# A change to a kernel

A Trainium2 kernel in raw Bass. Each change is traced through the code before it is run; then its result is given, and at the end why.

## The inputs

From the reference program:

~~~python
D_MODEL = 1024
BATCH = 1
SEQ = 256
DEPTH = 2
CHUNK = 64
Q_BLOCK = 128
EPS = 1e-6
FOX_HEAD_DIM = 64
FOX_WIDTH = D_MODEL // 4
FOX_HEADS = FOX_WIDTH // FOX_HEAD_DIM
HGRN_KEY_DIM = 128
HGRN_WIDTH = D_MODEL // 2
HGRN_HEADS = HGRN_WIDTH // 128
HGRN_VAL_DIM = HGRN_WIDTH // HGRN_HEADS
HGRN_FORGET_DIM = HGRN_HEADS * HGRN_KEY_DIM
S5_WIDTH = D_MODEL // 4
S5_GROUP = 16
S5_GROUPS = S5_WIDTH // S5_GROUP
S5_STATE = 64
MIX_WIDTH = FOX_WIDTH + HGRN_WIDTH + S5_WIDTH
D_FF = 2816
IN_SIZES = [FOX_WIDTH, FOX_WIDTH, FOX_WIDTH, FOX_HEADS,
            HGRN_FORGET_DIM, HGRN_FORGET_DIM, HGRN_WIDTH, HGRN_WIDTH,
            S5_WIDTH]
IN_WIDTH = sum(IN_SIZES)
IN_SPLITS = [int(v) for v in np.cumsum(IN_SIZES)[:-1]]
kernel_name = "hybrid_fox_hgrn2_s5_macaron"
~~~

The reference program's inputs, by name, type and shape:

~~~text
x: float32 [1, 256, 1024]
ffn1_norm: float32 [2, 1024]
ffn1_w_gate: float32 [2, 1024, 2816]
ffn1_w_up: float32 [2, 1024, 2816]
ffn1_w_down: float32 [2, 2816, 1024]
mix_norm: float32 [2, 1024]
w_in: float32 [2, 1024, 3076]
fox_f_bias: float32 [2, 4]
fox_q_gain: float32 [2, 64]
fox_k_gain: float32 [2, 64]
hgrn_lb: float32 [2, 512]
hgrn_o_gain: float32 [2, 512]
s5_lambda_re: float32 [2, 16, 64]
s5_lambda_im: float32 [2, 16, 64]
s5_log_step: float32 [2, 16]
s5_B_re: float32 [2, 16, 64, 16]
s5_B_im: float32 [2, 16, 64, 16]
s5_C_re: float32 [2, 16, 16, 64]
s5_C_im: float32 [2, 16, 16, 64]
s5_D: float32 [2, 256]
s5_glu_w: float32 [2, 256, 256]
s5_glu_b: float32 [2, 256]
w_out: float32 [2, 1024, 1024]
ffn2_norm: float32 [2, 1024]
ffn2_w_gate: float32 [2, 1024, 2816]
ffn2_w_up: float32 [2, 1024, 2816]
ffn2_w_down: float32 [2, 2816, 1024]
~~~

## The kernel

This version passes the check below. Parts that the changes do not touch are left out, as marked.

~~~python
from contextlib import ExitStack
import numpy as np
import concourse.bass as bass
from concourse import mybir
F32 = mybir.dt.float32
F32R = mybir.dt.float32r
U8 = mybir.dt.uint8
ALU = mybir.AluOpType
ACT = mybir.ActivationFunctionType
AX = mybir.AxisListType
P = 128
DEPTH = 2
T = 256
D = 1024
KT = D // P
FF = 2816
ITERS = FF // 256
FOX_HEADS, FOX_DIM = 4, 64
HEADS = 4
GROUPS, GROUP, STATE = 16, 16, 64
S5_TILES = GROUPS * STATE // P
CHUNK = 64
LAG = 4
NC = T // LAG
GATES = 64 + FOX_HEADS
EPS = 1e-6
FFN_UNITS = 3 * ITERS
IN_UNITS = 12
OUT_UNITS = 4
UNITS = 2 * FFN_UNITS + IN_UNITS + OUT_UNITS
SPLIT_UNITS = 2 * FFN_UNITS
QUARTERS = 4
IN_QUARTERS = QUARTERS * IN_UNITS
SLOTS = 8
RING = 3
AHEAD = 2
VISITS = UNITS // RING
COLS = {}
# ... lines 39 to 48 left out
NPAR = _at
LEVELS = [1, 2, 4, 8, 16, 32, 64]
NLEV = len(LEVELS)
NSTEP = NLEV + 2
KEY_ROWS = (4, 5, 0, 1)
TWO_PI = 2.0 * np.pi
PI_A = 6.28125
PI_B = float(np.float32(np.round((TWO_PI - PI_A) * 2.0 ** 22) / 2.0 ** 22))
PI_C = float(np.float32(TWO_PI - PI_A - PI_B))
ROUND = 1.5 * 2.0 ** 23
SCALARS = [-2.0, 1.0, 0.0]
class Steps:
    def __init__(self, engine, sem, layer, per_layer):
        self.engine, self.sem, self.base, self.per_layer, self.n = engine, sem, layer * per_layer, per_layer, 0
    def mark(self, instruction):
        self.n += 1
        return instruction.then_inc(self.sem, 1)
    def wait(self):
        if self.n:
            self.engine.wait_ge(self.sem, self.base + self.n)
    def close(self):
        assert self.n == self.per_layer, f"{self.n} steps in a layer, not {self.per_layer}"
DVE_STEPS = 67
POOL_STEPS = 70
def build(nc, xT, stream, params, gain0, consts, masks, out):
    ctx = ExitStack()
    with ctx:
        def sb(name, shape, dt=F32, where=ctx):
            return where.enter_context(nc.sbuf_tensor(name, shape, dt))
        def sem(name):
            return ctx.enter_context(nc.semaphore(name))
# ... lines 80 to 159 left out
        ps = ctx.enter_context(nc.psum_tensor("ps", [P, 8 * 512], F32))
        def bank(b, n=1):
            return ps[:, b * 512:(b + n) * 512]
        def out_bank(n):
            return bank((n + 2) % 4)
# ... lines 165 to 168 left out
        def scalar(value, shape):
            at = 5 * P + SCALARS.index(value)
            col = con[:, at:at + 1]
            for _ in shape[2:]:
                col = col.unsqueeze(1)
            return col.broadcast_to(shape)
        def by_tile(columns):
            return columns.rearrange("p (k c) -> p k c", c=FOX_HEADS)
        def at_rows(t, at):
            return t[:, :].rearrange("p (k c) -> p k c", c=GATES)[:, :, at:at + FOX_HEADS]
        def prm(name, a=0, n=None):
            at, size = COLS[name]
            return par[:, at + a:at + (size if n is None else a + n)]
# ... lines 182 to 208 left out
        x_ready = sem("x_ready")
        acc_done = sem("acc_done")
# ... lines 211 to 274 left out
        def _(sp):
            for q in range(QUARTERS):
                for s in range(2):
                    c = slice(q * 512, (q + 1) * 512)
                    sp.dma_start(raw[s][:, c], stream[s, :, c]).then_inc(first_loaded[q], 16)
            def load(n, slot):
                sp.dma_start(raw[slot][:, :], stream[bass.ds(n, 1), :, :].rearrange("o p c -> p (o c)")
                             ).then_inc(raw_loaded[slot], 16)
            def load_split(n, at, slot):
                sp.wait_ge(hi_written, n + 1)
                sp.wait_ge(lo_written, n + 1)
                load(at, slot)
            for l in range(DEPTH):
                def wait_in_split(n):
                    sp.wait_ge(in_lo_written, l * IN_QUARTERS + (n + 1) * QUARTERS)
                load_split(l * SPLIT_UNITS + 2, l * UNITS + 2, 2)
                with sp.Fori(1, ITERS) as i:
                    for p in range(RING):
                        load_split(l * SPLIT_UNITS + i * 3 + p, l * UNITS + i * 3 + p, p)
                for w in range(IN_UNITS):
                    if w < RING:
                        sp.wait_ge(hi_written, l * SPLIT_UNITS + FFN_UNITS + w + 1)
                        sp.wait_ge(lo_written, l * SPLIT_UNITS + FFN_UNITS + w + 1)
                    else:
                        wait_in_split(w - RING)
                    load(l * UNITS + FFN_UNITS + w, w % RING)
                for w in range(OUT_UNITS):
                    if w < RING:
                        wait_in_split(IN_UNITS - RING + w)
                    else:
                        sp.wait_ge(xs_ready, l + 1)
                    load(l * UNITS + FFN_UNITS + IN_UNITS + w, w)
                for p in range(RING):
                    sp.wait_ge(out_unit_done, l * OUT_UNITS + p + 1)
                    load(l * UNITS + FFN_UNITS + IN_UNITS + OUT_UNITS + p, p)
                with sp.Fori(1, ITERS) as i:
                    for p in range(RING):
                        load_split(l * SPLIT_UNITS + FFN_UNITS + i * 3 + p,
                                   l * UNITS + FFN_UNITS + IN_UNITS + OUT_UNITS + i * 3 + p, p)
                for p in range(AHEAD):
                    load_split((l + 1) * SPLIT_UNITS + p, (l + 1) * UNITS + p, p)
            for m in range(KT):
                sp.wait_ge(x_ready, 24 * (DEPTH - 1) + 16 + m + 1)
                sp.dma_start(out[:, m, :], x[:, m, :]).then_inc(out_stored, 16)
            sp.wait_ge(out_stored, 16 * KT)
        @block.gpsimd
        def _(pool):
            pool.memset(eps[:, :], EPS).then_inc(once, 1)
            pool.memset(tick[:, :], 0.0).then_inc(gu_read, 1)
            pool.memset(cos[:, :, 0:1], 1.0).then_inc(hi_written, RING)
            pool.memset(sin[:, :, 0:1], 0.0).then_inc(lo_written, RING)
            pool.memset(lbs[:, 7, :], 0.0).then_inc(units_done, RING)
# ... lines 327 to 331 left out
            pool.dma_start(mask[:, :], masks.rearrange("p j t -> p (j t)")).then_inc(consts_loaded, 16)
            def sum_squares(norm, first=False):
                for m in range(1, KT):
                    pool.wait_ge(sq_ready, norm * KT + m + 1)
                    if m == 1:
                        if not first:
                            pool.wait_ge(sums_done, norm)
                        a = sq[:, 0, :]
                    else:
                        pool.wait_ge(sumsq_added, norm * 7 + m - 1)
                        a = sumsq[:, :]
                    pool.tensor_tensor(sumsq[:, :], a, sq[:, m % 4, :], ALU.add).then_inc(sumsq_added, 1)
            sum_squares(0, first=True)
            for l in range(DEPTH):
                steps = Steps(pool, pool_step, l, POOL_STEPS)
                row = lambda i: rows[:, i, :]
                flat = [P, 2 * P]
                pool.wait_ge(s5_coef, l + 1)
# ... lines 350 to 403 left out
                for power in range(1, LAG):
# ... lines 405 to 414 left out
                    if power < LAG - 1:
                        steps.mark(last)
                    else:
                        last.then_inc(tables_ready, 1)
                pool.wait_ge(row_funs, l * 3 + 3)
# ... lines 420 to 428 left out
                for lag in reversed(range(LAG - 1)):
# ... lines 430 to 434 left out
                    steps.mark(pool.tensor_tensor(row(7), b_re, row(5), ALU.mult))
                    steps.wait()
                    pool.tensor_tensor(o_re, o_re, row(6), ALU.subtract)
                    last = pool.tensor_tensor(o_im, o_im, row(7), ALU.add)
                    if lag:
                        steps.mark(last)
                    else:
                        last.then_inc(tables_ready, 1)
                    b_re, b_im = o_re, o_im
                steps.close()
                sum_squares(l * 3 + 1)
                sum_squares(l * 3 + 2)
                sum_squares(l * 3 + 3)
        @block.scalar
        def _(e):
            def square(norm, m, first=False):
                if not first or m >= 4:
                    e.wait_ge(sumsq_added, norm * 7 + (m - 4 if m > 5 else 1 if m >= 4 else 0))
                e.activation(sq[:, m % 4, :], x[:, m, :], ACT.Square).then_inc(sq_ready, 1)
            def boundary(norm, hi_at, wait_x, gain):
                for m in range(KT):
                    wait_x(m)
                    if hi_at is None:
                        e.activation(h_hi[:, m, :], x[:, m, :], ACT.Copy, scale=gain[:, m:m + 1]
                                     ).then_inc(h_hi_ready, 1)
                    else:
                        e.activation(xg_hi[:, m, :], x[:, m, :], ACT.Copy, scale=gain[:, m:m + 1]
                                     ).then_inc(xg_hi_ready, 1)
                    square(norm, m)
            def split_hi(n, visit, slot):
                e.wait_ge(raw_loaded[slot], (visit + 1) * 16)
                e.wait_ge(units_done, n + 1)
                e.activation(hi[slot][:, :], raw[slot][:, :], ACT.Copy).then_inc(hi_written, 1)
            def ffn_start(n0, v0, norm, rstd_step):
                split_hi(n0 + 2, v0, 2)
                e.wait_ge(sums_done, norm + 1)
                e.activation(ln_ms[:, :], bank(3)[:, 0:T], ACT.Ln, scale=1.0 / D, bias=eps[:, :]
                             ).then_inc(rstd_steps, 1)
                e.wait_ge(rstd_steps, rstd_step)
                e.activation(rstd[:, :], ln_ms[:, :], ACT.Exp, scale=-0.5).then_inc(rstd_ready, 1)
                split_hi(n0 + 3, v0 + 1, 0)
            def ffn_steps(f, n0, v0, ahead, between=lambda: None, later=lambda: None):
                def gated(i, odd, after_silu=lambda: None, first=False):
                    e.wait_ge(gate_scaled, f * ITERS + i + 1)
                    e.activation(silu[:, :, :], gate[:, :, :], ACT.Silu).then_inc(silu_done, 1)
                    after_silu()
                    e.wait_ge(act_ready, f * ITERS + i + 1)
                    if not first:
                        e.wait_ge(units_done, n0 + i * 3 - 1 + RING)
                    e.activation(act_hi[odd][:, :, :], act[:, :, :], ACT.Copy).then_inc(act_hi_ready, 1)
                def split_three(i, first=False):
                    if not first:
                        split_hi(n0 + i * 3 + 5, v0 + i + 1, 2)
                    split_hi(n0 + i * 3 + 6, v0 + i + 2, 0)
                    split_hi(n0 + i * 3 + 7, v0 + i + 2, 1)
                gated(0, 0, first=True)
                split_hi(n0 + 4, v0 + 1, 1)
                split_hi(n0 + 5, v0 + 1, 2)
                split_three(0, first=True)
                gated(1, 1, first=True)
                split_three(1)
                between()
                gated(2, 0)
                split_three(2)
                later()
                gated(3, 1)
                split_three(3)
                with e.Fori(2, (ITERS - 3) // 2) as ii:
                    for odd in range(2):
                        gated(ii * 2 + odd, odd)
                        split_three(ii * 2 + odd)
                gated(ITERS - 3, 0)
                split_three(ITERS - 3)
                gated(ITERS - 2, 1)
                split_hi(n0 + FFN_UNITS - 1, v0 + ITERS - 1, 2)
                gated(ITERS - 1, 0, lambda: split_hi(n0 + FFN_UNITS, v0 + ITERS, 0) if ahead else None)
                if ahead:
                    split_hi(n0 + FFN_UNITS + 1, v0 + ITERS, 1)
            e.dma_start(g0[:, :], gain0).then_inc(x_loaded[0], 16)
            for q in range(QUARTERS):
                e.dma_start(x[:, 2 * q:2 * q + 2, :], xT[:, 2 * q:2 * q + 2, :]).then_inc(x_loaded[q], 16)
            e.wait_ge(once, 1)
            e.activation(ln_ms[:, 0:1], eps[:, :], ACT.Copy)
            for q in range(QUARTERS):
                e.wait_ge(x_loaded[q], 32 if q == 0 else 16)
                for m in (2 * q, 2 * q + 1):
                    e.activation(xg_hi[:, m, :], x[:, m, :], ACT.Copy, scale=g0[:, m:m + 1]
                                 ).then_inc(xg_hi_ready, 1)
                e.wait_ge(first_loaded[q], 32)
                for s in range(2):
                    c = slice(q * 512, (q + 1) * 512)
                    e.activation(hi[s][:, c], raw[s][:, c], ACT.Copy
                                 ).then_inc(first_hi if q < QUARTERS - 1 else hi_written, 1)
            for m in range(KT):
                square(0, m, first=True)
            e.wait_ge(consts_loaded, 32)
            for l in range(DEPTH):
                ffn_start(l * SPLIT_UNITS, l * VISITS, l * 3, l * 4 + 1)
                e.wait_ge(xg_lo_ready, l * 16 + 8)
                e.dma_start(par[:, :], params[l]
                            ).then_inc(par_loaded, 16)
                def parameters():
                    e.wait_ge(par_loaded, l * 16 + 16)
                    e.activation(rows[:, 7, :], prm("row_step"), ACT.Exp)
                    e.activation(s5s[:, 0, :], prm("log_step"), ACT.Exp).then_inc(s5_dt, 1)
                    e.wait_ge(s5_args, l * 2 + 1)
# ... lines 541 to 543 left out
                    e.activation(s5s[:, 4, :], s5s[:, 3, :], ACT.Sin).then_inc(s5_funs, 1)
                    e.activation(s5s[:, 5, :], s5s[:, 3, :], ACT.Sin, scale=0.5).then_inc(s5_funs, 1)
                    e.wait_ge(rows_cleared, 2)
                    for at in (0, 64):
                        last = e.activation(at_rows(forget_hi, at), by_tile(prm("w_forget")), ACT.Copy)
                    last.then_inc(forget_split, 1)
                def row_functions():
                    e.wait_ge(row_args, l + 1)
                    e.activation(rows[:, 0, :], rows[:, 0, :], ACT.Exp).then_inc(row_funs, 1)
                    e.activation(rows[:, 2, :], rows[:, 1, :], ACT.Sin).then_inc(row_funs, 1)
                    e.activation(rows[:, 3, :], rows[:, 1, :], ACT.Sin, scale=0.5).then_inc(row_funs, 1)
                ffn_steps(l * 2, l * SPLIT_UNITS, l * VISITS, False, parameters, row_functions)
                quarter = iter(range(IN_QUARTERS))
                def split_in(count):
                    for c in (next(quarter) for _ in range(count)):
                        n, part = c // QUARTERS, c % QUARTERS
                        if part == 0:
                            e.wait_ge(raw_loaded[n % RING], (l * VISITS + ITERS + n // RING + 1) * 16)
                        e.wait_ge(in_used, l * IN_QUARTERS + c + 1)
                        e.activation(in_hi[c % SLOTS][:, :], raw[n % RING][:, part * 512:(part + 1) * 512], ACT.Copy
                                     ).then_inc(in_hi_written, 1)
                split_in(4)
                def wait_x1(m):
                    e.wait_ge(x_ready, l * 24 + m + 1)
                boundary(l * 3 + 1, None, wait_x1, prm("gain_mix"))
                split_in(4)
                e.wait_ge(sums_done, l * 3 + 2)
                e.activation(ln_ms[:, :], bank(7)[:, 0:T], ACT.Ln, scale=1.0 / D, bias=eps[:, :]).then_inc(rstd_steps, 1)
                e.activation(rstd_tok[:, 2:4], bank(7)[:, T:T + 2], ACT.Ln, scale=1.0 / D, bias=eps[:, :]
                             ).then_inc(rstd_steps, 1)
                e.wait_ge(rstd_steps, l * 4 + 3)
                e.activation(rstd_tok[:, 0:2], rstd_tok[:, 2:4], ACT.Exp, scale=-0.5)
                e.activation(rstd[:, :], ln_ms[:, :], ACT.Exp, scale=-0.5).then_inc(rstd_ready, 1)
                e.wait_ge(lag_done, l + 1)
                e.activation(lag_out[:, :], bank(6)[:, 0:192], ACT.Copy).then_inc(lag_ready, 1)
# ... lines 579 to 584 left out
                e.wait_ge(af_abs, l + 1)
                e.activation(fl[:, 1, :], fl[:, 1, :], ACT.Exp, scale=-1.0).then_inc(af_exp, 1)
                e.wait_ge(af_exp, l + 1)
                e.activation(fl[:, 1, :], fl[:, 1, :], ACT.Ln, bias=ones[0:GATES, 0:1]).then_inc(af_ln, 1)
                split_in(4)
                def values(n, dst):
                    e.wait_ge(rstd_ready, l * 3 + 2)
                    e.wait_ge(in_used, l * IN_QUARTERS + (n + 1) * QUARTERS + SLOTS)
                    for t in range(2):
                        e.activation(dst(t), bank(4 + n % 2)[:, t * 256:(t + 1) * 256], ACT.Copy,
                                     scale=rstd_tok[:, t:t + 1]).then_inc(proj_act, 1)
                def fox_norm(w):
                    e.wait_ge(proj_dve, l * 9 + 6 + w)
                    e.activation(fsq[:, w, :], fqk[:, w, :, :].rearrange("p a t -> p (a t)"), ACT.Square
                                 ).then_inc(fsq_ready, 1)
                def fox_rms():
                    for w in range(2):
                        e.wait_ge(fsum_done, l * 2 + w + 1)
                        e.activation(fsq[:, w, :], bank(6 + w), ACT.Ln, scale=1.0 / FOX_DIM, bias=eps[:, :]
                                     ).then_inc(fln, 1)
                    for w in range(2):
                        e.wait_ge(fln, l * 2 + w + 1)
                        e.activation(fsq[:, w, :], fsq[:, w, :], ACT.Exp, scale=-0.5).then_inc(frn_ready, 1)
                def fox_exp(t):
                    e.wait_ge(max_ready, l * 2 + 2 - t)
                    for hd in range(FOX_HEADS):
                        part = sc[:, hd, 0:P] if t == 0 else sc[:, hd, P:384]
                        e.activation(part, part, ACT.Exp, bias=fst[:, 1, t * 4 + hd:t * 4 + hd + 1],
                                     accum_out=fst[:, 2, t * 4 + hd:t * 4 + hd + 1]).then_inc(exp_done, 1)
# ... lines 614 to 625 left out
                split_in(4)
                values(7, lambda t: v_b[:, t, 0:256])
                fox_rms()
                split_in(4)
                values(8, lambda t: v_b[:, t, 256:512])
                split_in(4)
                fox_exp(1)
                values(9, lambda t: fv[:, t, :])
                fox_exp(0)
                e.wait_ge(pt_done, l * 2 + 1)
# ... lines 636 to 642 left out
                e.wait_ge(osum_done, l + 1)
                e.activation(orn[:, :], bank(2, 2), ACT.Ln, scale=1.0 / P, bias=eps[:, :]).then_inc(oln, 1)
                e.wait_ge(oln, l + 1)
                e.activation(osq[:, :], orn[:, :], ACT.Exp, scale=-0.5).then_inc(orn_ready, 1)
                e.wait_ge(fo_done, l + 1)
                e.activation(fsq[:, 0, :], bank(4), ACT.Copy).then_inc(mix_fox, 1)
                e.wait_ge(proj_dve, l * 9 + 9)
                e.activation(bg[:, :, :], bg[:, :, :], ACT.Silu).then_inc(bg_ready, 1)
                split_hi(l * SPLIT_UNITS + FFN_UNITS, l * VISITS + 16, 0)
                split_hi(l * SPLIT_UNITS + FFN_UNITS + 1, l * VISITS + 16, 1)
                def wait_x2(m):
                    e.wait_ge(x_ready, l * 24 + 8 + m + 1)
                boundary(l * 3 + 2, l * 2 + 1, wait_x2, prm("gain_ffn2"))
                ffn_start(l * SPLIT_UNITS + FFN_UNITS, l * VISITS + 16, l * 3 + 2, l * 4 + 4)
                ffn_steps(l * 2 + 1, l * SPLIT_UNITS + FFN_UNITS, l * VISITS + 16, True)
                def wait_x3(m):
                    e.wait_ge(x_ready, l * 24 + 16 + m + 1)
                boundary(l * 3 + 3, l * 2 + 2, wait_x3, prm("gain_next"))
        @block.tensor
        def _(pe):
            def three(acc, w_hi, w_lo, a_hi, a_lo, start, stop):
                pe.matmul(acc, w_hi, a_hi, start=start, stop=False, skip_group_check=True)
                pe.matmul(acc, w_hi, a_lo, start=False, stop=False, skip_group_check=True)
                return pe.matmul(acc, w_lo, a_hi, start=False, stop=stop, skip_group_check=True)
            def down_acc(m):
                return bank(m // 2)[:, (m % 2) * T:(m % 2 + 1) * T]
            def row_sums(norm, tokens, b):
                pe.wait_ge(consts_loaded, 32)
                pe.wait_ge(sumsq_added, norm * 7 + 7)
                last = pe.matmul(bank(b)[:, 0:T], ones, sumsq[:, :], start=True, stop=True)
                if tokens:
                    for t in range(2):
                        last = pe.matmul(bank(b)[:, T + t:T + t + 1], sumsq[:, t * P:(t + 1) * P], ones[:, 0:1],
                                         start=True, stop=True, skip_group_check=True)
                last.then_inc(sums_done, 1)
            def ffn(f, n0, norm, begin):
                for k in range(KT):
                    pe.wait_ge(xg_lo_ready, f * KT + k + 1)
                    if k == 0:
                        pe.wait_ge(lo_written, begin)
                    if k == 6:
                        pe.wait_ge(lo_written, n0 + 2 + RING)
                    elif k % 2 == 0:
                        pe.wait_ge(first_lo, k + 2)
                    for m in range(2):
                        for s in range(2):
                            w = k * 256 + m * P
                            last = three(bank(4 + m)[:, s * T:(s + 1) * T], hi[s][:, w:w + P], lo[s][:, w:w + P],
                                         xg_hi[:, k, :], xg_lo[:, k, :], k == 0 and s == 0, k == KT - 1)
                last.then_inc(units_done, 2)
                row_sums(norm, False, 3)
                def gate_up(half, n, slot, b):
                    pe.wait_ge(lo_written, n + 1 + RING)
                    for m in range(2):
                        for k in range(KT):
                            w = k * 256 + m * P
                            last = three(bank(b + m)[:, half * T:(half + 1) * T], hi[slot][:, w:w + P],
                                         lo[slot][:, w:w + P], xg_hi[:, k, :], xg_lo[:, k, :],
                                         k == 0, k == KT - 1)
                    last.then_inc(units_done, 1)
                def step(i, g, first=False):
                    n = n0 + i * 3 + 2
                    pe.wait_ge(gu_read, f * ITERS + i + 1)
                    gate_up(0, n, 2, 4 + 2 * g)
                    gate_up(1, n + 1, 0, 4 + 2 * g)
                    pe.wait_ge(lo_written, n + 3 + RING)
                    pe.wait_ge(act_lo_ready, f * ITERS + i + 1)
                    for m in range(KT):
                        for k in range(2):
                            w = k * D + m * P
                            last = three(down_acc(m), hi[1][:, w:w + P], lo[1][:, w:w + P],
                                         act_hi[1 - g][:, k, :], act_lo[1 - g][:, k, :],
                                         first and m % 2 == 0 and k == 0, False)
                    last.then_inc(units_done, 1)
                step(0, 1, True)
                with pe.Fori(0, (ITERS - 3) // 2) as ii:
                    step(ii * 2 + 1, 0)
                    step(ii * 2 + 2, 1)
                step(ITERS - 2, 0)
                pe.wait_ge(lo_written, n0 + FFN_UNITS + RING)
                pe.wait_ge(act_lo_ready, f * ITERS + ITERS)
                for m in range(KT):
                    for k in range(2):
                        w = k * D + m * P
                        last = three(down_acc(m), hi[2][:, w:w + P], lo[2][:, w:w + P],
                                     act_hi[0][:, k, :], act_lo[0][:, k, :], False, k == 1)
                    if m % 2 == 1 and m < KT - 1:
                        last.then_inc(acc_done, 1)
                last.then_inc(units_done, 1)
            pe.wait_ge(zeros_set, 1)
            for _ in range(18):
                pe.matmul(bank(0), zero[:, 0:P], zero[:, :], start=True, stop=True, skip_group_check=True)
            for l in range(DEPTH):
                ffn(l * 2, l * SPLIT_UNITS, l * 3, l * (SPLIT_UNITS + 2) + RING)
                dve_units = [0, 1, 2, 3, 4, 5, 6, 10, 11]
                def quarter_ready(n, part):
                    pe.wait_ge(in_lo_written, l * IN_QUARTERS + n * QUARTERS + part + 1)
                def unit_ready(n):
                    if n - 2 in dve_units:
                        pe.wait_ge(proj_dve, l * 9 + dve_units.index(n - 2) + 1)
                    elif n >= 2:
                        pe.wait_ge(proj_act, l * 6 + (n - 2 - 7) * 2 + 2)
                def project(n, at_tile={}):
                    unit_ready(n)
                    b = bank(4 + n % 2)
                    for k in range(KT):
# ... lines 749 to 756 left out
                        for m in range(2):
                            last = three(b[:, m * T:(m + 1) * T], w_hi[:, w + m * P:w + m * P + P],
                                         w_lo[:, w + m * P:w + m * P + P], h_hi[:, k, :], h_lo[:, k, :],
                                         k == 0 and m == 0, k == KT - 1)
                        if k % 2 == 1:
                            last.then_inc(in_used, 1)
# ... lines 763 to 795 left out
                def lag_matrix():
                    pe.wait_ge(tables_ready, l * 2 + 2)
                    for h in range(2):
                        for part, name in enumerate(("bt_re", "bt_im")):
                            for q in range(4):
                                jj = q * 2 + h
                                last = pe.matmul(bank(6)[32 * q:32 * q + 32, h * 96:(h + 1) * 96],
                                                 prm(name, jj * 32, 32), c_out[:, part, jj, 0:3, :],
                                                 start=h == 0 and part == 0, stop=part == 1, skip_group_check=True)
                    last.then_inc(lag_done, 1)
# ... lines 806 to 828 left out
                def fox_sums(w):
                    pe.wait_ge(fsq_ready, l * 2 + w + 1)
                    if w == 0:
                        pe.wait_ge(y_ready, l + 1)
                    else:
                        pe.wait_ge(sg_ready, l + 1)
                    pe.matmul(bank(6 + w), halves, fsq[:, w, :], start=True, stop=True).then_inc(fsum_done, 1)
# ... lines 836 to 856 left out
                def s5_glu():
                    pe.wait_ge(z_ready, l + 1)
                    pe.wait_ge(af_abs, l + 1)
                    for m in range(2):
                        for k in range(2):
                            last = pe.matmul(bank(7)[:, m * T:(m + 1) * T], prm("glu_w", k * T + m * P, P),
                                             z[:, k, :], start=k == 0, stop=k == 1, skip_group_check=True)
                    last.then_inc(glu_done, 1)
                def fox_scores(t, first):
                    n, tok = (t + 1) * P, slice(t * P, (t + 1) * P)
                    dst = lambda hd: bank(6 + hd % 2)[:, hd // 2 * n:(hd // 2 + 1) * n]
# ... lines 868 to 878 left out
                    def sums(hd):
                        last = pe.matmul(dst(hd), fl[:, 3, tok], fl[:, KEY_ROWS[hd], 0:n], start=False, stop=True,
                                         skip_group_check=True)
                        if hd == FOX_HEADS - 1:
                            last.then_inc(sc_done, 1)
# ... lines 884 to 929 left out
                def hgrn_sums():
                    pe.wait_ge(osq_ready, l + 1)
                    for b in range(2):
                        last = pe.matmul(bank(2 + b), ones, osq[:, b * 512:(b + 1) * 512], start=True, stop=True)
                    last.then_inc(osum_done, 1)
                def forget():
                    pe.wait_ge(forget_ready, l + 1)
                    for k in range(KT):
                        last = three(bank(7)[0:GATES, 0:T], forget_hi[:, k * GATES:(k + 1) * GATES], forget_lo[:, k * GATES:(k + 1) * GATES],
                                     h_hi[:, k, :], h_lo[:, k, :], k == 0, k == KT - 1)
                    last.then_inc(af_done, 1)
# ... lines 941 to 959 left out
                def project_out(n, tiles, last_part):
                    for k in tiles:
# ... lines 962 to 967 left out
                        for m in range(2):
                            last = pe.matmul(out_bank(n)[:, m * T:(m + 1) * T],
                                             raw[n][:, k * 256 + m * P:k * 256 + m * P + P], a,
                                             start=k == 6 and m == 0, stop=last_part and k == tiles[-1],
                                             skip_group_check=True)
                    if last_part:
# ... lines 974 to 977 left out
                for n in range(2):
                    pe.wait_ge(raw_loaded[n], (l * VISITS + ITERS + 4 + 1) * 16)
                    project_out(n, (6, 7, 0, 1), False)
                pe.wait_ge(mix_hgrn, l + 1)
                for n in range(2):
                    project_out(n, (2, 3, 4, 5), True)
                pe.wait_ge(raw_loaded[2], (l * VISITS + ITERS + 4 + 1) * 16)
                project_out(2, (6, 7, 0, 1, 2, 3, 4, 5), True)
                pe.wait_ge(raw_loaded[3], (l + 1) * 16)
                project_out(3, (6, 7, 0, 1, 2, 3, 4, 5), True)
                ffn(l * 2 + 1, l * SPLIT_UNITS + FFN_UNITS, l * 3 + 2, l * SPLIT_UNITS + FFN_UNITS + 2 + RING)
        @block.vector
        def _(v):
            def acc(m):
                return bank(m // 2)[:, (m % 2) * T:(m % 2 + 1) * T]
            def split_lo(n, slot):
                v.wait_ge(hi_written, n + 1 + RING)
                v.tensor_tensor(lo[slot][:, :], raw[slot][:, :], hi[slot][:, :].bitcast(F32), ALU.subtract
                                ).then_inc(lo_written, 1)
            def rest_of_x(f, m, gain):
                if f is None:
                    v.wait_ge(h_hi_ready, l * KT + m + 1)
                    v.scalar_tensor_tensor(h_lo[:, m, :], x[:, m, :], gain[:, m:m + 1], h_hi[:, m, :].bitcast(F32),
                                           ALU.mult, ALU.subtract).then_inc(h_lo_ready, 1)
                    return
                v.wait_ge(xg_hi_ready, f * KT + m + 1)
                v.scalar_tensor_tensor(xg_lo[:, m, :], x[:, m, :], gain[:, m:m + 1], xg_hi[:, m, :].bitcast(F32),
                                       ALU.mult, ALU.subtract).then_inc(xg_lo_ready, 1)
            def boundary(wait_acc, scale, f, gain, acc=acc):
                for m in range(KT):
                    wait_acc(m)
                    v.scalar_tensor_tensor(x[:, m, :], acc(m), scale, x[:, m, :], ALU.mult, ALU.add
                                           ).then_inc(x_ready, 1)
                    if m >= 1:
                        rest_of_x(f, m - 1, gain)
                rest_of_x(f, KT - 1, gain)
            def gated(f, i, g, n_up, norm, after_act=lambda: None):
                both = bank(4 + 2 * g, 2).rearrange("p (m s t) -> p m s t", m=2, s=2)
                wide = rstd[:, :].unsqueeze(1).broadcast_to([P, 2, T])
                v.wait_ge(rstd_ready, norm + 1)
                v.wait_ge(units_done, n_up + 1 + RING)
                v.tensor_tensor(gate[:, :, :], both[:, :, 0, :], wide, ALU.mult).then_inc(gate_scaled, 1)
                v.tensor_tensor(up[:, :, :], both[:, :, 1, :], wide, ALU.mult).then_inc(gu_read, 1)
                v.wait_ge(silu_done, f * ITERS + i + 1)
                v.wait_ge(gu_read, f * ITERS + i + 2)
                v.tensor_tensor(act[:, :, :], silu[:, :, :], up[:, :, :], ALU.mult).then_inc(act_ready, 1)
                after_act()
                v.wait_ge(act_hi_ready, f * ITERS + i + 1)
                v.tensor_tensor(act_lo[g][:, :, :], act[:, :, :], act_hi[g][:, :, :].bitcast(F32), ALU.subtract
                                ).then_inc(act_lo_ready, 1)
            def ffn_steps(f, n0, norm, ahead, between=lambda: None, later=lambda: None):
                def split_three(i, first=False):
                    if not first:
                        split_lo(n0 + i * 3 + 5, 2)
                    split_lo(n0 + i * 3 + 6, 0)
                    split_lo(n0 + i * 3 + 7, 1)
                split_lo(n0 + 2, 2)
                split_lo(n0 + 3, 0)
                gated(f, 0, 0, n0, norm)
                split_lo(n0 + 4, 1)
                split_lo(n0 + 5, 2)
                split_three(0, first=True)
                gated(f, 1, 1, n0 + 3, norm)
                split_three(1)
                between()
                gated(f, 2, 0, n0 + 6, norm)
                split_three(2)
                later()
                with v.Fori(1, (ITERS - 3) // 2) as ii:
                    for g in (1, 0):
                        i = ii * 2 + 2 - g
                        gated(f, i, g, n0 + i * 3, norm)
                        split_three(i)
                gated(f, ITERS - 2, 1, n0 + 3 * (ITERS - 2), norm)
                split_lo(n0 + FFN_UNITS - 1, 2)
                gated(f, ITERS - 1, 0, n0 + 3 * (ITERS - 1), norm,
                      lambda: split_lo(n0 + FFN_UNITS, 0) if ahead else None)
                if ahead:
                    split_lo(n0 + FFN_UNITS + 1, 1)
# ... lines 1057 to 1059 left out
            for q in range(QUARTERS):
                for m in (2 * q, 2 * q + 1):
                    rest_of_x(0, m, g0)
                for s in range(2):
# ... lines 1064 to 1068 left out
                    v.tensor_tensor(lo[s][:, c], raw[s][:, c], hi[s][:, c].bitcast(F32), ALU.subtract
                                    ).then_inc(first_lo if q < QUARTERS - 1 else lo_written, 1)
            v.wait_ge(consts_loaded, 32)
            for l in range(DEPTH):
# ... lines 1073 to 1107 left out
                def coefficients():
# ... lines 1109 to 1150 left out
                    st.wait()
                    v.tensor_scalar(coef[:, 2, :], coef[:, 1, :], -1.0, None, ALU.mult).then_inc(s5_coef, 1)
                    v.wait_ge(forget_split, l + 1)
                    for at in (0, 64):
# ... lines 1155 to 1158 left out
                def wait_ffn1(m):
                    if m < KT - 2:
                        v.wait_ge(acc_done, l * 6 + m // 2 + 1)
                    else:
                        v.wait_ge(units_done, l * SPLIT_UNITS + FFN_UNITS + RING)
                quarter = iter(range(IN_QUARTERS))
                def split_in(count):
                    for c in (next(quarter) for _ in range(count)):
                        n, part = c // QUARTERS, c % QUARTERS
                        v.wait_ge(in_hi_written, l * IN_QUARTERS + c + 1)
                        v.tensor_tensor(in_lo[c % SLOTS][:, :], raw[n % RING][:, part * 512:(part + 1) * 512],
                                        in_hi[c % SLOTS][:, :].bitcast(F32), ALU.subtract
                                        ).then_inc(in_lo_written, 1)
                split_in(4)
                boundary(wait_ffn1, 0.5, None, prm("gain_mix"))
                wide = rstd[:, :].unsqueeze(1).broadcast_to([P, 2, T])
                def take_lags():
                    v.wait_ge(in_used, l * IN_QUARTERS + QUARTERS + SLOTS)
                    r = rstd[:, :].rearrange("p (c i) -> p i c", i=LAG)
                    for m in range(2):
                        last = v.tensor_tensor(u[:, m, :].rearrange("p (i c) -> p i c", i=LAG),
                                               bank(4)[:, m * T:(m + 1) * T].rearrange("p (c i) -> p i c", i=LAG), r,
                                               ALU.mult)
                    last.then_inc(proj_dve, 1)
                def take(n, dst):
                    v.wait_ge(in_used, l * IN_QUARTERS + (n + 1) * QUARTERS + SLOTS)
                    v.tensor_tensor(dst, bank(4 + n % 2).rearrange("p (m t) -> p m t", m=2), wide, ALU.mult
                                    ).then_inc(proj_dve, 1)
# ... lines 1187 to 1343 left out
                def fox_probabilities(t):
                    v.wait_ge(exp_done, l * 8 + 8 - 4 * t)
                    at, n = t * P, (t + 1) * P
                    st.mark(v.reciprocal(fst[:, 3, t * 4:t * 4 + 4], fst[:, 2, t * 4:t * 4 + 4]))
                    st.wait()
                    v.tensor_tensor(sc[:, :, at:at + n], sc[:, :, at:at + n],
                                    fst[:, 3, t * 4:t * 4 + 4].unsqueeze(2).broadcast_to([P, 4, n]), ALU.mult
                                    ).then_inc(p_ready, 1)
# ... lines 1352 to 1368 left out
                for hd in range(HEADS):
                    last = v.scalar_tensor_tensor(hgrn_out[:, hd, :], orn[:, hd * T:(hd + 1) * T], prm("o_gain", hd, 1),
                                                  bg[:, hd, :], ALU.mult, ALU.mult)
                last.then_inc(mix_hgrn, 1)
                st.close()
                split_lo(l * SPLIT_UNITS + FFN_UNITS, 0)
                split_lo(l * SPLIT_UNITS + FFN_UNITS + 1, 1)
                def wait_out(m):
                    if m % 2 == 0:
                        v.wait_ge(out_unit_done, l * OUT_UNITS + m // 2 + 1)
                boundary(wait_out, 1.0, l * 2 + 1, prm("gain_ffn2"),
                         lambda m: out_bank(m // 2)[:, (m % 2) * T:(m % 2 + 1) * T])
                ffn_steps(l * 2 + 1, l * SPLIT_UNITS + FFN_UNITS, l * 3 + 2, True)
                def wait_ffn2(m):
                    if m < KT - 2:
                        v.wait_ge(acc_done, l * 6 + 3 + m // 2 + 1)
                    else:
                        v.wait_ge(units_done, l * SPLIT_UNITS + 2 * FFN_UNITS + RING)
                boundary(wait_ffn2, 0.5, l * 2 + 2, prm("gain_next"))
def _tiles(w, cols):
    k = w.shape[0] // P
    return w.reshape(k, P, cols // 256, 256).transpose(2, 1, 0, 3).reshape(cols // 256, P, k * 256)
def _unit_stream(inputs, l):
    def ffn(name):
        g = _tiles(inputs[name + "_w_gate"][l], FF)
        u = _tiles(inputs[name + "_w_up"][l], FF)
        d = inputs[name + "_w_down"][l].reshape(ITERS, 2, P, D).transpose(0, 2, 1, 3).reshape(ITERS, P, 2 * D)
        order = [g[0], u[0]]
        for i in range(1, ITERS):
            order += [g[i], u[i], d[i - 1]]
        return order + [d[ITERS - 1]]
    w = inputs["w_in"][l]
    a = FOX_HEADS * FOX_DIM
    b = 3 * a + FOX_HEADS
    parts = {"q": w[:, 0:a], "k": w[:, a:2 * a], "v": w[:, 2 * a:3 * a], "bq": w[:, b:b + 512],
             "bf": w[:, b + 512:b + 1024], "bi": w[:, b + 1024:b + 1536], "bg": w[:, b + 1536:b + 2048],
             "u": w[:, b + 2048:b + 2304]}
    cols = np.concatenate([parts[n] for n in ("u", "bf", "bq", "q", "k", "bi", "v", "bg")], axis=1)
    w_in = list(_tiles(cols, IN_UNITS * 256))
    w_out = list(_tiles(inputs["w_out"][l], D))
    return ffn("ffn1") + w_in + w_out + ffn("ffn2")
def _params(inputs, l):
    par = np.zeros((P, NPAR), np.float32)
    def put(name, a):
        at, n = COLS[name]
        par[:a.shape[0], at:at + n] = a
    def cols(v):
        return v.reshape(-1, P).T
    place = [4 * (n % 2) + n // 2 for n in range(S5_TILES)]
    def states(v):
        return cols(v)[:, place]
    def by_row(v):
        return np.repeat(v.reshape(2, 4, 1, P), 32, axis=2).reshape(2, P, P).transpose(1, 0, 2).reshape(P, 2 * P)
    put("gain_mix", cols(inputs["mix_norm"][l]))
    put("gain_ffn2", cols(inputs["ffn2_norm"][l]))
    put("gain_next", cols(inputs["ffn1_norm"][(l + 1) % DEPTH]))
    put("lam_re", states(inputs["s5_lambda_re"][l].reshape(-1)))
    put("lam_im", states(inputs["s5_lambda_im"][l].reshape(-1)))
    put("log_step", states(np.repeat(inputs["s5_log_step"][l], STATE)))
    put("row_re", by_row(inputs["s5_lambda_re"][l].reshape(-1)))
    put("row_im", by_row(inputs["s5_lambda_im"][l].reshape(-1)))
    put("row_step", by_row(np.repeat(inputs["s5_log_step"][l], STATE)))
    put("lb_logit", np.concatenate([cols(inputs["hgrn_lb"][d]) for d in range(DEPTH)], axis=1))
    put("later_layer", np.full((P, 1), 1.0 if l else 0.0, np.float32))
    put("o_gain", cols(inputs["hgrn_o_gain"][l]))
    put("skip", cols(inputs["s5_D"][l]))
    put("glu_b", cols(inputs["s5_glu_b"][l]))
    put("q_gain", np.tile(inputs["fox_q_gain"][l], 2)[:, None])
    put("k_gain", np.tile(inputs["fox_k_gain"][l], 2)[:, None])
    rows = np.r_[0:FOX_HEADS, 64:64 + FOX_HEADS]
    bias, query, key = np.zeros((GATES, 1)), np.zeros((GATES, 2)), np.zeros((GATES, FOX_HEADS, 2))
    bias[rows, 0] = np.tile(inputs["fox_f_bias"][l], 2)
    query[0:FOX_HEADS, 0] = query[64:, 1] = 1.0
    for hd in range(FOX_HEADS):
        key[64 + hd, hd, 0], key[hd, hd, 1] = -1.0, 1.0
    put("f_bias", bias)
    put("query_rows", query)
    put("key_rows", key.reshape(GATES, -1))
    forget = inputs["w_in"][l][:, 3 * 256:3 * 256 + FOX_HEADS]
    put("w_forget", forget.reshape(KT, P, FOX_HEADS).transpose(1, 0, 2).reshape(P, -1))
    put("glu_w", inputs["s5_glu_w"][l].reshape(2, P, 256).transpose(1, 0, 2).reshape(P, -1))
    for name, src in (("b_re", "s5_B_re"), ("b_im", "s5_B_im")):
        w = inputs[src][l]
        a = np.zeros((P, 2, P), np.float32)
        for g in range(GROUPS):
            r, c = (g * GROUP) % P, (g % 2) * STATE
            a[r:r + GROUP, g // 8, c:c + STATE] = w[g].T
        put(name, a.reshape(P, -1))
    for name, src, turn in (("c_re", "s5_C_re", 1), ("c_im", "s5_C_im", 1), ("bt_re", "s5_B_re", 0),
                            ("bt_im", "s5_B_im", 0)):
        w = inputs[src][l]
        a = np.zeros((P, S5_TILES, 32), np.float32)
        for g in range(GROUPS):
            r, c = (g % 2) * STATE, (g % 2) * GROUP
            a[r:r + STATE, g // 2, c:c + GROUP] = w[g].T if turn else w[g]
        put(name, a[:, place, :].reshape(P, -1))
    return par
def _constants():
    i = np.arange(P)
    causal = np.where(i[:, None] >= i[None, :], 0.0, -1e30)
    con = np.concatenate([np.eye(P), np.ones((P, P)), (i[:, None] // 64 == i[None, :] // 64),
                          np.zeros((P, P)), causal,
                          np.tile(np.array(SCALARS), (P, 1))], axis=1).astype(np.float32)
    masks = []
    for size in LEVELS:
        masks.append((i[:, None] // (2 * size) == i[None, :] // (2 * size))
                     & (i[:, None] % (2 * size) < size) & (i[None, :] % (2 * size) >= size))
    return con, np.stack(masks, axis=1).astype(np.uint8)
def kernel(**inputs):
    import concourse.bacc as bacc
    from concourse.bass_utils import run_bass_kernel_spmd
    inputs = {k: np.asarray(v) for k, v in inputs.items()}
    con, masks = _constants()
    arrays = {
        "xT": np.ascontiguousarray(inputs["x"][0].T.reshape(KT, P, T).transpose(1, 0, 2)),
        "stream": np.stack([u for l in range(DEPTH) for u in _unit_stream(inputs, l)]
                           + [np.zeros((P, 2048), np.float32)] * AHEAD),
        "params": np.stack([_params(inputs, l) for l in range(DEPTH)]),
        "gain0": np.ascontiguousarray(inputs["ffn1_norm"][0].reshape(-1, P).T),
        "consts": con, "masks": masks,
    }
    nc = bacc.Bacc("TRN2", target_bir_lowering=False, num_devices=1)
    args = {n: nc.dram_tensor(n, a.shape, mybir.dt.from_np(a.dtype), kind="ExternalInput").ap()
            for n, a in arrays.items()}
    out = nc.dram_tensor("out", (P, KT, T), F32, kind="ExternalOutput").ap()
    build(nc, out=out, **args)
    got = run_bass_kernel_spmd(nc, [arrays], core_ids=[0]).results[0]["out"]
    return np.ascontiguousarray(got.transpose(1, 0, 2).reshape(D, T).T)[None]
~~~

## The check

Each version is built for the chip and then run in the instruction-level simulator with its race detector on. The run must end, and the outputs must be finite and agree with the reference within bounds. A version can fail by a data race, a semaphore race, a deadlock, NaN or inf, wrong values, a read of memory that it has not written, or a refusal by the build. The simulator fills memory that was never written with NaN and refuses most reads of bytes that still belong to an earlier tile.

## Change 1, to the kernel above

~~~diff
--- before.py
+++ after.py
@@ -311,7 +311,7 @@
                     for p in range(RING):
                         load_split(l * SPLIT_UNITS + FFN_UNITS + i * 3 + p,
                                    l * UNITS + FFN_UNITS + IN_UNITS + OUT_UNITS + i * 3 + p, p)
-                for p in range(AHEAD):
+                for p in range(AHEAD if l < DEPTH - 1 else 0):
                     load_split((l + 1) * SPLIT_UNITS + p, (l + 1) * UNITS + p, p)
             for m in range(KT):
                 sp.wait_ge(x_ready, 24 * (DEPTH - 1) + 16 + m + 1)
@@ -444,7 +444,8 @@
                 steps.close()
                 sum_squares(l * 3 + 1)
                 sum_squares(l * 3 + 2)
-                sum_squares(l * 3 + 3)
+                if l < DEPTH - 1:
+                    sum_squares(l * 3 + 3)
         @block.scalar
         def _(e):
             def square(norm, m, first=False):
@@ -466,7 +467,8 @@
                 e.wait_ge(units_done, n + 1)
                 e.activation(hi[slot][:, :], raw[slot][:, :], ACT.Copy).then_inc(hi_written, 1)
             def ffn_start(n0, v0, norm, rstd_step):
-                split_hi(n0 + 2, v0, 2)
+                if norm:
+                    split_hi(n0 + 2, v0, 2)
                 e.wait_ge(sums_done, norm + 1)
                 e.activation(ln_ms[:, :], bank(3)[:, 0:T], ACT.Ln, scale=1.0 / D, bias=eps[:, :]
                              ).then_inc(rstd_steps, 1)
@@ -525,6 +527,7 @@
                     c = slice(q * 512, (q + 1) * 512)
                     e.activation(hi[s][:, c], raw[s][:, c], ACT.Copy
                                  ).then_inc(first_hi if q < QUARTERS - 1 else hi_written, 1)
+            split_hi(2, 0, 2)
             for m in range(KT):
                 square(0, m, first=True)
             e.wait_ge(consts_loaded, 32)
@@ -654,10 +657,11 @@
                     e.wait_ge(x_ready, l * 24 + 8 + m + 1)
                 boundary(l * 3 + 2, l * 2 + 1, wait_x2, prm("gain_ffn2"))
                 ffn_start(l * SPLIT_UNITS + FFN_UNITS, l * VISITS + 16, l * 3 + 2, l * 4 + 4)
-                ffn_steps(l * 2 + 1, l * SPLIT_UNITS + FFN_UNITS, l * VISITS + 16, True)
+                ffn_steps(l * 2 + 1, l * SPLIT_UNITS + FFN_UNITS, l * VISITS + 16, l < DEPTH - 1)
                 def wait_x3(m):
                     e.wait_ge(x_ready, l * 24 + 16 + m + 1)
-                boundary(l * 3 + 3, l * 2 + 2, wait_x3, prm("gain_next"))
+                if l < DEPTH - 1:
+                    boundary(l * 3 + 3, l * 2 + 2, wait_x3, prm("gain_next"))
         @block.tensor
         def _(pe):
             def three(acc, w_hi, w_lo, a_hi, a_lo, start, stop):
@@ -676,6 +680,7 @@
                                          start=True, stop=True, skip_group_check=True)
                 last.then_inc(sums_done, 1)
             def ffn(f, n0, norm, begin):
+                head, tail = f == 0, f == 2 * DEPTH - 1
                 for k in range(KT):
                     pe.wait_ge(xg_lo_ready, f * KT + k + 1)
                     if k == 0:
@@ -684,16 +689,19 @@
                         pe.wait_ge(lo_written, n0 + 2 + RING)
                     elif k % 2 == 0:
                         pe.wait_ge(first_lo, k + 2)
+                    if k == 5 and not head:
+                        row_sums(norm, False, 3)
                     for m in range(2):
                         for s in range(2):
                             w = k * 256 + m * P
                             last = three(bank(4 + m)[:, s * T:(s + 1) * T], hi[s][:, w:w + P], lo[s][:, w:w + P],
                                          xg_hi[:, k, :], xg_lo[:, k, :], k == 0 and s == 0, k == KT - 1)
                 last.then_inc(units_done, 2)
-                row_sums(norm, False, 3)
-                def gate_up(half, n, slot, b):
+                def gate_up(half, n, slot, b, between=lambda: None):
                     pe.wait_ge(lo_written, n + 1 + RING)
                     for m in range(2):
+                        if m == 1:
+                            between()
                         for k in range(KT):
                             w = k * 256 + m * P
                             last = three(bank(b + m)[:, half * T:(half + 1) * T], hi[slot][:, w:w + P],
@@ -703,7 +711,7 @@
                 def step(i, g, first=False):
                     n = n0 + i * 3 + 2
                     pe.wait_ge(gu_read, f * ITERS + i + 1)
-                    gate_up(0, n, 2, 4 + 2 * g)
+                    gate_up(0, n, 2, 4 + 2 * g, lambda: row_sums(norm, False, 3) if head and first else None)
                     gate_up(1, n + 1, 0, 4 + 2 * g)
                     pe.wait_ge(lo_written, n + 3 + RING)
                     pe.wait_ge(act_lo_ready, f * ITERS + i + 1)
@@ -726,7 +734,7 @@
                         w = k * D + m * P
                         last = three(down_acc(m), hi[2][:, w:w + P], lo[2][:, w:w + P],
                                      act_hi[0][:, k, :], act_lo[0][:, k, :], False, k == 1)
-                    if m % 2 == 1 and m < KT - 1:
+                    if m < KT - 1 and (tail or m % 2 == 1):
                         last.then_inc(acc_done, 1)
                 last.then_inc(units_done, 1)
             pe.wait_ge(zeros_set, 1)
@@ -1003,14 +1011,15 @@
                 v.wait_ge(xg_hi_ready, f * KT + m + 1)
                 v.scalar_tensor_tensor(xg_lo[:, m, :], x[:, m, :], gain[:, m:m + 1], xg_hi[:, m, :].bitcast(F32),
                                        ALU.mult, ALU.subtract).then_inc(xg_lo_ready, 1)
-            def boundary(wait_acc, scale, f, gain, acc=acc):
+            def boundary(wait_acc, scale, f, gain, acc=acc, more=True):
                 for m in range(KT):
                     wait_acc(m)
                     v.scalar_tensor_tensor(x[:, m, :], acc(m), scale, x[:, m, :], ALU.mult, ALU.add
                                            ).then_inc(x_ready, 1)
-                    if m >= 1:
+                    if m >= 1 and more:
                         rest_of_x(f, m - 1, gain)
-                rest_of_x(f, KT - 1, gain)
+                if more:
+                    rest_of_x(f, KT - 1, gain)
             def gated(f, i, g, n_up, norm, after_act=lambda: None):
                 both = bank(4 + 2 * g, 2).rearrange("p (m s t) -> p m s t", m=2, s=2)
                 wide = rstd[:, :].unsqueeze(1).broadcast_to([P, 2, T])
@@ -1378,13 +1387,15 @@
                         v.wait_ge(out_unit_done, l * OUT_UNITS + m // 2 + 1)
                 boundary(wait_out, 1.0, l * 2 + 1, prm("gain_ffn2"),
                          lambda m: out_bank(m // 2)[:, (m % 2) * T:(m % 2 + 1) * T])
-                ffn_steps(l * 2 + 1, l * SPLIT_UNITS + FFN_UNITS, l * 3 + 2, True)
+                ffn_steps(l * 2 + 1, l * SPLIT_UNITS + FFN_UNITS, l * 3 + 2, l < DEPTH - 1)
                 def wait_ffn2(m):
-                    if m < KT - 2:
+                    if l == DEPTH - 1 and m < KT - 1:
+                        v.wait_ge(acc_done, l * 6 + 3 + m + 1)
+                    elif m < KT - 2:
                         v.wait_ge(acc_done, l * 6 + 3 + m // 2 + 1)
                     else:
                         v.wait_ge(units_done, l * SPLIT_UNITS + 2 * FFN_UNITS + RING)
-                boundary(wait_ffn2, 0.5, l * 2 + 2, prm("gain_next"))
+                boundary(wait_ffn2, 0.5, l * 2 + 2, prm("gain_next"), more=l < DEPTH - 1)
 def _tiles(w, cols):
     k = w.shape[0] // P
     return w.reshape(k, P, cols // 256, 256).transpose(2, 1, 0, 3).reshape(cols // 256, P, k * 256)
@@ -1481,8 +1492,7 @@
     con, masks = _constants()
     arrays = {
         "xT": np.ascontiguousarray(inputs["x"][0].T.reshape(KT, P, T).transpose(1, 0, 2)),
-        "stream": np.stack([u for l in range(DEPTH) for u in _unit_stream(inputs, l)]
-                           + [np.zeros((P, 2048), np.float32)] * AHEAD),
+        "stream": np.stack([u for l in range(DEPTH) for u in _unit_stream(inputs, l)]),
         "params": np.stack([_params(inputs, l) for l in range(DEPTH)]),
         "gain0": np.ascontiguousarray(inputs["ffn1_norm"][0].reshape(-1, P).T),
         "consts": con, "masks": masks,
~~~

### Trace

1. The hunks in order.
- SP: the `AHEAD` loads into `raw[0]`, `raw[1]` are dropped for l=1.
- Pool: `sum_squares(6)` is dropped (`sumsq`, `sq_ready`, `sumsq_added`).
- ACT `ffn_start`: `split_hi(n0 + 2, v0, 2)` is skipped for norm 0, and `split_hi(2, 0, 2)` moves ahead of the squares (`raw[2]`, `hi[2]`, `hi_written`).
- ACT: `ahead` is false for l=1; the last `boundary` (`xg_hi`, `sq`) is dropped.
- PE `ffn`: `row_sums` (bank 3, `sums_done`) moves to k=5 for f=1,2,3 and into the first `gate_up` for f=0.
- PE tail, f=3: `acc_done` is incremented for every m<7.
- DVE: `more` drops `rest_of_x` in the last boundary, `ahead` is false for l=1, `wait_ffn2` waits per m.
- Host: `stream` loses two zero units.

2. Constants: ITERS=11, FFN_UNITS=33, UNITS=82, SPLIT_UNITS=66, VISITS=27. `stream` now has 164 units, 0..163. The highest remaining load for l=1 is 82+33+12+4+30+2=163, in bounds. Layer 0's ahead loads read 82 and 83.

3. Dropped tail work. Gone are `load_split(132..133)`, `split_hi(132..133)`, `split_lo(132..133)`, the last ACT boundary with its `x_ready` and `sumsq_added` waits, `rest_of_x(4, m)` with its `xg_hi_ready` waits, and `sum_squares(6)`. Does a remaining wait need their increments? The highest PE wait is `lo_written >= n0 + FFN_UNITS + RING` = 99+33+3=135. Units 0..131 plus the initial 3 give 135, so it is met. `xg_lo_ready` is needed up to 3·8+8=32, supplied by f=0..3. The final stores wait on `x_ready` 41..48, still incremented by the `x` updates. `rest_of_x` never wrote `x`. No waiter is orphaned.

4. Moved `split_hi(2, 0, 2)`. It waits `raw_loaded[2] >= 16`. SP issues that load after `hi_written >= 3` and `lo_written >= 3`, both set by Pool's memsets of RING. It waits `units_done >= 3`, also a memset value. ACT's increments to `hi_written` keep their order (units 0, 1, 2, then 3), so DVE's `split_lo(2, 2)` at `hi_written >= 6` still means unit 2. Nothing it waits on depends on the squares.

5. Head, f=0: can `row_sums` inside `step(0, 1, True)` deadlock? Before it PE waits `gu_read >= 1` (Pool's memset) and `lo_written >= 6` (`split_lo(2, 2)`, DVE's first step in `ffn_steps`). `row_sums` needs `sumsq_added >= 7`, from Pool and the squares, free of PE. ACT then runs Ln on `bank(3)`, Exp, and `split_hi(3, 1, 0)` at `units_done >= 4`, already 5. DVE runs `split_lo(3, 0)`, giving 7, which `gate_up(1, 3, 0, 6)` needs. The chain completes. The `start=True` matmul goes to bank 3 while the open groups are in banks 6 and 7; the Trainium skill, PSUM — Partial Sum Buffer, confines the clearing to the bank written.

6. Head: is ACT's read of `bank(3)[:, 0:T]` finished before `down_acc(6)` writes it? PE waits `act_lo_ready >= 1`, behind `gated`'s `rstd_ready >= 1`, behind Exp, behind `rstd_steps >= 1` from the Ln. That ordering holds.

7. `row_sums` at k=5 for f=1,2,3 overwrites bank 3. Who read it last? For f=2 it is DVE's boundary reading `acc(6)`, `acc(7)`; for f=1,3 `out_bank(1)` = bank 3 (m=2,3). PE waits `sumsq_added >= norm * 7 + 7`. Pool's last add waits `sq_ready >= norm * 8 + 8`, the square of m=7, which follows `wait_x(7)`, the `x_ready` value from DVE's eighth update. All eight reads are therefore complete. That wait depends on ACT's boundary only, not on later PE work. Afterwards ACT reaches `split_hi(n0 + 2)` at `units_done >= n0 + 3` = 36 for f=1, already reached, then the Ln on bank 3 while PE writes banks 4 and 5. `sums_done` keeps its order, one per norm. Pool's reuse of `sumsq` is still guarded by `wait_ge(sums_done, norm)`.

8. Tail counts of `acc_done`. f=0,1,2 give 3 each, 9 in total = l·6+3 for l=1. f=3 adds 7, values 10..16. `wait_ffn2(m)` waits 10+m for m=0..6, and m=7 falls through `elif m < KT - 2` to `units_done >= 66+66+3` = 135. Each increment sits on the last matmul of its m. The Trainium skill, TensorE: Matmul & The Clock Gate, states that matmuls complete in program order, so value 10+m means `down_acc(m)` is final. Every wait is met by one increment, and DVE reads finished columns.

9. Which bank does each m occupy? `down_acc(m)` is `bank(m // 2)[:, (m % 2) * T:(m % 2 + 1) * T]`, and `acc(m)` is the same slice. With T=256, m=0 is columns 0:256 of bank 0 (bytes 0..1023) and m=1 is columns 256:512 (bytes 1024..2047), on all 128 partitions. The old code incremented only at odd m and both m of a pair waited on `m // 2 + 1`, so DVE entered a bank only after PE had left it; m=6 waited on `units_done`. That pairing is the guard the tail now removes.

10. The tail trip by trip. m=0: six matmuls into the lower half of bank 0, `acc_done` becomes 10. PE has no wait inside this loop and goes straight on to m=1, six matmuls into the upper half of bank 0. DVE waits only `acc_done >= 10`, then issues `v.scalar_tensor_tensor(x[:, m, :], acc(m), ...)` reading bank 0. Is anything else holding DVE until 11? Its previous work is `gated(3, 10, 0, ...)`, ending in the increment of `act_lo_ready` to 44, which PE itself waits on before the loop. With `ahead` false no `split_lo` follows, so DVE is idle at the wait when 10 arrives. No line orders the read of `acc(0)` against the m=1 matmuls. Middle trip: m=2 reads bank 1 at 12, unordered against m=3's writes; m=4 likewise in bank 2. Last: m=6 reads bank 3 at 16, unordered against m=7's writes. The odd m are clear, since PE has moved to the next bank.

11. Are disjoint columns enough? The Trainium skill, PSUM — Partial Sum Buffer, says a TensorE write and a VectorE read on one bank and quadrant collide even at different addresses, and that guards must go by bank. The kernel is raw Bass, so the semaphores written are the only guard. Four unordered pairs remain, the first in bank 0.

12. The mixer's use of banks 2 and 3 lies partly in left-out lines; step 7 rests only on printed waits.

13. Weighing. Counts, bounds and wait chains close in steps 2 to 8, so a deadlock or a semaphore race is not expected. The one fault is in the last feed-forward: DVE's read of `acc(0)` against PE's writes to `down_acc(1)` in bank 0, missing an order on every schedule. Since the bytes are disjoint, a pass remains possible if only byte overlap is flagged. The forecast is a PSUM bank conflict reported as a data race.

Verdict before the run: it fails with a data race (chance of passing: 24 in 100).

### Result

The version failed with a data race.

~~~text
PsumBankConflict: PSUM bank conflict (core 0): DVE READ(ps) and the earlier PE WRITE(ps) both use PSUM bank 0, partitions 0-31, and nothing orders them: the earlier instruction is PE instruction #8248 and engine DVE is only synchronized with PE instructions through #8242.
Prior Instruction I-7415 :  PE Matmult out=[dt.float32@ps_set+256:[[4096, 128], [1, 256]]] in=[dt.float32r@act_hi0_set+256:[[512, 128], [1, 256]], dt.float32r@lo2_set+1152:[[2048, 128], [1, 128]]] start_tensor_calc=False stop_tensor_calc=True tile_size=(128, 128) tile_position=(0, 0)  update:S[acc_done]++1
Current Instruction I-8915 : DVE TensorScalarPtr wait:S[acc_done]>=10 out=[dt.float32@x_set:[[2048, 128], [1, 256]]] in=[dt.float32@ps_set:[[4096, 128], [1, 256]], 0.5, dt.float32@x_set:[[2048, 128], [1, 256]]] op0=AluOpType.mult reverse0=False op1=AluOpType.add reverse1=False apply_transpose=False is_tensor_scalar_addr=False is_scalar_tensor_tensor=True is_tensor_tensor_scan=False negate_second_output=False  update:S[x_ready]++1
~~~

## Trying a fix

Step 10 found it: DVE I-8915, released at `acc_done` 10 through PE #8242, conflicts in bank 0 with PE #8248 (I-7415: `ps` +256, `lo2` +1152, m=1, k=1). The repair releases whole banks; m=2, 4 and 6 need it too, so both the increments and the waits return to pairs.

~~~diff
--- before.py
+++ after.py
@@ -681,5 +681,5 @@
                 last.then_inc(sums_done, 1)
             def ffn(f, n0, norm, begin):
-                head, tail = f == 0, f == 2 * DEPTH - 1
+                head = f == 0
                 for k in range(KT):
                     pe.wait_ge(xg_lo_ready, f * KT + k + 1)
@@ -735,5 +735,5 @@
                         last = three(down_acc(m), hi[2][:, w:w + P], lo[2][:, w:w + P],
                                      act_hi[0][:, k, :], act_lo[0][:, k, :], False, k == 1)
-                    if m < KT - 1 and (tail or m % 2 == 1):
+                    if m % 2 == 1 and m < KT - 1:
                         last.then_inc(acc_done, 1)
                 last.then_inc(units_done, 1)
@@ -1390,7 +1390,5 @@
                 ffn_steps(l * 2 + 1, l * SPLIT_UNITS + FFN_UNITS, l * 3 + 2, l < DEPTH - 1)
                 def wait_ffn2(m):
-                    if l == DEPTH - 1 and m < KT - 1:
-                        v.wait_ge(acc_done, l * 6 + 3 + m + 1)
-                    elif m < KT - 2:
+                    if m < KT - 2:
                         v.wait_ge(acc_done, l * 6 + 3 + m // 2 + 1)
                     else:
~~~

The last feed-forward again raises `acc_done` to 10, 11 and 12 after m=1, 3 and 5. DVE waits for those values for its pairs, and for `units_done` 135 for m=6 and 7, so PE has left each bank before the read. Both sides change together, so no count is orphaned. The remaining risk is a fault in the moved `row_sums` or the dropped tail work; the run reached the final boundary, which makes that small. Chance of passing: 93 in 100.

The patched version passed the check.

The run confirms that whole-bank release passes the simulator's check, with the rest of the change kept; the patched version was not run on a chip. The patch cures the fault and adds no more order than banks require. It gives up the change's finer tail: the updates of m=0, 2 and 4 wait for the next m, and that of m=6 for m=7. No other printed place shows the slip. The kept hunks were tested only together.

## Why change 1 failed

The rule is the one cited from the PSUM page in step 11: two engines on one bank and quadrant collide even at different addresses, so guards go by bank. A chip would be harmed when the accesses overlap: error status 1004 and mostly wrong reads. Before the change, the increment at odd m and the shared wait on `m // 2 + 1` protected banks 0 to 2, and `units_done` protected bank 3.

The trace in hindsight. Step 10 decided it, and step 11 supplied the bank rule; step 8's counts hold too, but they order only the matmuls up to and including those of the m that is read. One detail of step 5 is inexact: when `between()` runs at m=1, the group in bank 6 has already stopped and the group in bank 7 has not started, so neither is open; the matmul into bank 3 is harmless either way. Step 13's doubt, "if only byte overlap is flagged", is settled: the message reports a bank conflict on disjoint columns. The pairs named for banks 1, 2 and 3 were not shown by the failing run, which stopped at bank 0; the patched version restores the guard for all four. It keeps the edits examined in steps 2 to 7, so together they pass in the simulator.

To carry over. When a change makes a PE completion signal finer so that DVE can read PSUM earlier, map each signalled slice to its bank. A read of one half of a bank must be ordered against PE's writes to the other half on the same quadrants: either the read waits until they are finished, as here, or PE waits for the read before it starts them.
